# A change to a kernel

A Trainium2 kernel in raw Bass. Each change is traced through the code before it is run; then its result is given, and at the end why.

## The inputs

From the reference program:

~~~python
D_MODEL = 1024
BATCH = 1
SEQ = 256
DEPTH = 2
DEC_BATCH = 8
DEC_SEQ = 1
PAST_LEN = 2048
PAGE_SIZE = 128
N_A = DEPTH // 2
N_B = DEPTH - N_A
PLE_DIM = 256
CONV_W = 31
N_HEADS = 16
QK_NOPE = 64
QK_ROPE = 32
V_HEAD = 64
Q_LORA = 384
KV_LORA = 256
ROPE_THETA = 10000.0
SCALE = 1.0 / math.sqrt(QK_NOPE + QK_ROPE)
N_GROUPS = 4
EXPERTS_PER_GROUP = 8
N_EXPERTS = N_GROUPS * EXPERTS_PER_GROUP
TOP_K = 2
EXPERT_FF = 512
MOE_BLOCK = 128
Q_BLOCK = 128
EPS = 1e-6
kernel_name = 'yoco_conformer_mla_hmoe_step'
~~~

The reference program's inputs, by name, type and shape:

~~~text
x_prompt: float32 [1, 256, 1024]
x_sample: float32 [8, 1, 1024]
cache_conv: float32 [1, 8, 30, 1024]
cache_latent: float32 [160, 128, 256]
cache_kpe: float32 [160, 128, 32]
page_table: int32 [8, 16]
p_prompt: float32 [2, 1, 256, 256]
p_sample: float32 [2, 8, 1, 256]
g_mix: float32 [2, 1024]
g_ffn: float32 [2, 1024]
g_ple: float32 [2, 1024]
g_final: float32 [1024]
conv_w_in: float32 [1, 1024, 2048]
conv_b_in: float32 [1, 2048]
conv_w_dw: float32 [1, 31, 1024]
conv_b_dw: float32 [1, 1024]
conv_ln_g: float32 [1, 1024]
conv_ln_b: float32 [1, 1024]
conv_w_out: float32 [1, 1024, 1024]
conv_b_out: float32 [1, 1024]
g_kv_in: float32 [1024]
w_dkv: float32 [1024, 256]
g_kv_lat: float32 [256]
w_kr: float32 [1024, 32]
w_uk: float32 [256, 16, 64]
w_uv: float32 [256, 16, 64]
w_dq: float32 [1, 1024, 384]
g_q_lat: float32 [1, 384]
w_uq: float32 [1, 384, 1536]
w_o: float32 [1, 1024, 1024]
w_group: float32 [2, 1024, 4]
b_group: float32 [2, 4]
w_inner: float32 [2, 1024, 4, 8]
b_inner: float32 [2, 4, 8]
w_exp_gate: float32 [2, 32, 1024, 512]
w_exp_up: float32 [2, 32, 1024, 512]
w_exp_down: float32 [2, 32, 512, 1024]
w_ple_gate: float32 [2, 1024, 1024]
b_ple_gate: float32 [2, 1024]
w_ple_proj: float32 [2, 256, 1024]
~~~

## The kernel

This version passes the check below. Parts that the changes do not touch are left out, as marked.

~~~python
from contextlib import ExitStack
import concourse.bass as bass
from concourse import mybir
import numpy as np
F32 = mybir.dt.float32
BF16 = mybir.dt.bfloat16
I32 = mybir.dt.int32
U32 = mybir.dt.uint32
ALU = mybir.AluOpType
ACT = mybir.ActivationFunctionType
AX = mybir.AxisListType
P = 128
D = 1024
DC = D // P
SEQ = 256
NB = 8
T = SEQ + NB
# ... lines 18 to 25 left out
QL, KL = 384, 256
# ... lines 27 to 30 left out
TOPK = 2
# ... lines 32 to 35 left out
SLOT = 32
MAX_OVER = T * TOPK // SLOT
MOST_MORE = (T - 1) // SLOT
PER = P // SLOT
OCT = 8
WIDE = OCT * SLOT
# ... lines 42 to 46 left out
DOUBLES = 4
BEFORE, BETWEEN = 3, 5
ORDER = []
for _p in range(E):
    _k, _r = divmod(_p - FIXED - BEFORE, BETWEEN + 1)
    ORDER += [_p] * (2 if _r == 0 and 0 <= _k < DOUBLES else 1)
TURNS = len(ORDER)
FIRST = [ORDER.index(_p) for _p in range(E)]
LAST = [TURNS - 1 - ORDER[::-1].index(_p) for _p in range(E)]
CUT = E - PER
QUADS = TURNS // PER
# ... lines 58 to 63 left out
SHIFT = SEQ + PER * (STEPS - 1)
NEG = -1e30
CONST = {}
_at = 0
# ... lines 68 to 74 stand in the diff
VEC = {"g_mix": 0, "g_ffn": 16, "g_ple": 32, "g_final": 48, "b_in": 56, "b_dw": 72, "ln_g": 80, "ln_b": 88,
       "b_out": 96, "g_kv_in": 104, "b_ple": 112, "g_lat": 128, "g_q": 128 + KC}
NVEC = 128 + KC + QC
def constants():
    c = np.zeros((P, NCONST), np.float32)
    def put(name, rows, value):
        a, n = CONST[name]
        c[rows, a:a + n] = value
    i = np.arange(P)
    put("ident", slice(None), np.eye(P))
    put("before", slice(None), i[:, None] < i[None, :])
    diagonal = np.where(i[None, :] <= i[:, None], 0.0, NEG)
    put("mask", slice(None), np.concatenate([diagonal, np.zeros((P, P)), diagonal], axis=1))
# ... lines 88 to 92 left out
    both = np.concatenate([cos, cos, -sin, sin], axis=0)
    put("rope", slice(0, 64), both)
    put("rope", slice(64, 128), both)
    put("iota", slice(None), np.arange(WIDE)[None, :])
    put("steps", slice(None), SLOT * np.arange(1, 9)[None, :])
    put("valid", slice(None), np.stack([i < n for _, n in TILES], axis=1))
    put("heads", slice(None), (i[:, None] % 32) == np.arange(H)[None, :])
    put("own", slice(0, NB), (i[None, :] // H) == np.arange(NB)[:, None])
    put("sub", slice(None), (i % 8)[:, None])
# ... lines 102 to 107 stand in the diff
class Names:
    pass
class Count:
    def __init__(self, ctx, nc, name):
        self.sem = ctx.enter_context(nc.semaphore(name))
        self.base = 0
    def at(self, n):
        return self.base + n
    def ended(self, n):
        self.base += n
def setup_state(nc, ctx):
# ... lines 119 to 126 left out
    s.hT = sb("hT", [P, DC, T])
# ... lines 128 to 137 left out
    s.ps = ctx.enter_context(nc.psum_tensor("ps", [P, 8, 512], F32))
# ... lines 139 to 151 left out
    s.down_done = Count(ctx, nc, "down_done")
# ... lines 153 to 155 left out
    s.added = Count(ctx, nc, "added")
    s.comb_mm = Count(ctx, nc, "comb_mm")
    s.y_act = Count(ctx, nc, "y_act")
    s.y_dve = Count(ctx, nc, "y_dve")
    s.g_ready = Count(ctx, nc, "g_ready")
    s.g_half = Count(ctx, nc, "g_half")
# ... lines 162 to 196 left out
    s.ple_out = Count(ctx, nc, "ple_out")
# ... lines 198 to 232 left out
    for layer in range(2):
# ... lines 234 to 237 left out
        ov.comb_mm, ov.added = sem("ov_comb_mm", layer), sem("ov_added", layer)
        ov.sel_half, ov.sel_ready = sem("ov_sel_half", layer), sem("ov_sel_ready", layer)
        ov.xs_mm, ov.xs_out = sem("ov_xs_mm", layer), sem("ov_xs_out", layer)
        ov.g_half, ov.g_ready = sem("ov_g_half", layer), sem("ov_g_ready", layer)
# ... lines 242 to 248 left out
def col(s, name, rows=slice(None)):
    a, n = CONST[name]
    return s.const[rows, a:a + n]
# ... lines 252 to 259 left out
def turn(pe, s, g, pieces, banks=4):
    if g >= banks:
        sem = (s.turned_out_dve, s.turned_out_act)[g % 2]
        pe.wait_ge(sem.sem, (g - banks) // 2 + 1)
    for src, at in pieces:
# ... lines 265 to 267 left out
        last = pe.transpose(s.ps[0:m, 8 - banks + g % banks, at:at + n], src, col(s, "ident", slice(0, n))[:, 0:n])
    last.then_inc(s.turned.sem, 1)
def turned_copy(nc, engine, s, g, copies, banks=4, on_act=None):
    on_act = g % 2 == 1 if on_act is None else on_act
    engine.wait_ge(s.turned.sem, g + 1)
    bank = s.ps[:, 8 - banks + g % banks, :]
    for dst, src in copies:
        if not on_act:
            last = nc.vector.tensor_copy(dst, src(bank))
        else:
            last = nc.scalar.copy(dst, src(bank))
    last.then_inc((s.turned_out_dve, s.turned_out_act)[g % 2].sem, 1)
def cols_of(m, n, at=0):
# ... lines 281 to 334 left out
def conv_stage(nc, s, io, ctxT):
    with ExitStack() as ctx:
# ... lines 337 to 340 left out
        rows = sb("tap_rows", [P, D])
# ... lines 342 to 344 left out
        tap_rows, tail, last_rows = rows[0:CW, :], rows[0:CTX, :], late[0:NB, :]
# ... lines 346 to 361 left out
        norm = rms_norm(nc, s, s.hT, s.uT, VEC["g_mix"], squares)
# ... lines 363 to 367 left out
        for c in chunk:
            first.append(([(xin[0:n, i, c * P:(c + 1) * P], t0) for i, (t0, n) in enumerate(TILES)],
                          [(s.hT[:, c, :], cols_of(P, T))]))
# ... lines 371 to 379 left out
        for i in range(2):
            for k in range(PLE // P):
                side.append(([(pin[0:n, i, j, k * P:(k + 1) * P], t0) for j, (t0, n) in enumerate(TILES)],
# ... lines 383 to 388 left out
        with nc.Block() as block:
            @block.sync
            def _(sp):
                sp.dma_start(col(s, "ident"), io["constants"][:, 0:P]).then_inc(s.ident_in.sem, 16)
# ... lines 393 to 428 left out
            def _(pe):
# ... lines 430 to 455 left out
                for m in range(DC):
# ... lines 457 to 472 left out
                    for k in side_after.get(m, ()):
# ... lines 474 to 487 left out
            def _(act):
# ... lines 489 to 491 left out
                def diagonal(i):
                    c = pe_chunks[i]
                    for q in range(PER):
                        for j in range(STEPS):
                            done = nc.scalar.activation(diag[:, i, q, j, :], col(s, "fold"), ACT.Copy,
                                                        scale=moved[:, q, c, PER * j:PER * j + 1])
                    done.then_inc(s.conv_diag_act.sem, 1)
                def move(i, some):
                    c = pe_chunks[i]
                    act.wait_ge(s.conv_z.sem, s.conv_z.at(c + 1))
                    for p, q in some:
                        done = nc.scalar.copy(copies_of[SLOT * p:SLOT * (p + 1), i, q, 0:SHIFT],
# ... lines 504 to 527 left out
                for k in range(1, len(first), 2):
                    turned_copy(nc, act, s, g0 + k, first[k][1])
                    if k < DC:
                        act.wait_ge(s.turned_out_act.sem, (g0 + k + 1) // 2)
                        c = chunk[k]
                        nc.scalar.activation(squares[:, c, :], s.hT[:, c, :], ACT.Square).then_inc(s.squares_act.sem, 1)
                act.wait_ge(s.turned_out_dve.sem, DC // 2 + 1)
                for c in range(0, DC, 2):
                    nc.scalar.activation(raw[:, c, :], s.hT[:, c, :], ACT.Copy, scale=gain(c)).then_inc(s.raw_act.sem, 1)
# ... lines 537 to 540 left out
                for p, q in blocks:
                    done = nc.scalar.copy(moved[SLOT * p:SLOT * (p + 1), q, :, 0:CW - p],
# ... lines 543 to 583 left out
            def _(dve):
                link = chained(dve, s.dve)
                V = nc.vector
                def diagonal(i):
                    c = pe_chunks[i]
                    for q in range(PER):
                        done = V.tensor_tensor(
                            diag[:, i, q],
                            col(s, "fold").rearrange("p (a m) -> p a m", a=1).broadcast_to([P, STEPS, SLOT]),
# ... lines 593 to 613 left out
                for c in range(1, DC, 2):
                    V.tensor_scalar(raw[:, c, :], s.hT[:, c, :], gain(c), None, ALU.mult).then_inc(s.raw_dve.sem, 1)
# ... lines 616 to 694 left out
        def mean_and_squares(pe):
# ... lines 696 to 702 left out
            for k, (pieces, _) in enumerate(ends):
# ... lines 704 to 706 left out
        def silu(act):
# ... lines 708 to 717 left out
            for k, (_, copies) in enumerate(ends):
# ... lines 719 to 746 left out
def project_residual(nc, s, layer, squares, w, xT, kc, bias=None, before=None, ready=None, on_act=None, on_dve=None,
                     on_sync=None):
    with nc.Block() as block:
# ... lines 750 to 752 left out
        def _(act):
# ... lines 754 to 756 left out
            for c in range(DC - 1):
                act.wait_ge(s.proj_out.sem, s.proj_out.at(c + 1))
                nc.scalar.activation(squares[:, c, :], s.hT[:, c, :], ACT.Square).then_inc(s.squared.sem, 1)
# ... lines 760 to 776 left out
        def _(dve):
            if on_dve is not None:
                on_dve(dve)
            for m in range(DC):
                dve.wait_ge(s.proj_mm.sem, s.proj_mm.at(m + 1))
                if bias is None:
                    add = nc.vector.tensor_tensor(s.hT[:, m, :], s.ps[:, m % 2, 0:T], s.hT[:, m, :], ALU.add)
                else:
                    add = nc.vector.scalar_tensor_tensor(out=s.hT[:, m, :], in0=s.ps[:, m % 2, 0:T],
                                                         scalar=s.vec[:, bias + m:bias + m + 1], in1=s.hT[:, m, :],
# ... lines 787 to 798 left out
def routed(pe, s, layer, c):
    return pe.matmul(s.ps[0:G + E, 2, 0:T], s.router[:, layer, c, :], s.hT[:, c, :], start=(c == 0), stop=(c == DC - 1))
# ... lines 801 to 809 left out
def load_up(engine, s, io, slot, index, sem):
    up = up_view(s, slot)
    for a, w in enumerate((io["w_exp_gate"], io["w_exp_up"])):
# ... lines 813 to 823 left out
def expert_up(pe, s, up, xT, bank, ready=None):
# ... lines 825 to 838 left out
def route_stage(nc, s, io, layer, m):
    with ExitStack() as ctx:
        def sb(name, shape, dt=F32):
            return ctx.enter_context(nc.sbuf_tensor(f"{name}{layer}", shape, dt))
        rows = m.u_rows
        later, owner = sb("later", [1, MAX_OVER, E]), sb("owner", [1, MAX_OVER])
# ... lines 845 to 867 left out
        passed, four = sb("passed", [P, free, DOUBLES]), sb("four", [P, free])
# ... lines 869 to 877 left out
        square = rows[:, 0, 0:T]
        g0 = s.groups
        groups = []
        for i, (t0, n) in enumerate(TILES):
            for half in range(2):
                dst = rows[0:n, i, :].rearrange("t (c p) -> t c p", c=DC)[:, :, 64 * half:64 * half + 64]
                groups.append(([(s.hT[:, c, t0:t0 + n], (c % 4) * P) for c in range(4 * half, 4 * half + 4)],
# ... lines 885 to 891 left out
        def busy(pe, n):
            for k in range(n):
                pe.matmul(s.ps[:, 3, 0:T], s.ones[:], s.hT[:, k % DC, :], start=True, stop=True)
        with nc.Block() as block:
# ... lines 896 to 899 left out
            def _(pe):
# ... lines 901 to 903 left out
                for i, (t0, n) in enumerate(TILES):
# ... lines 905 to 907 left out
                for i, (t0, n) in enumerate(TILES):
                    last = pe.transpose(s.ps[0:n, 0, 64 * i:64 * i + G + E], logitsT[:, t0:t0 + n],
                                        col(s, "ident", slice(0, G + E))[:, 0:G + E])
# ... lines 911 to 935 left out
            def _(act):
                nc.scalar.activation(square, s.hT[:, DC - 1, :], ACT.Square).then_inc(s.squared.sem, 1)
# ... lines 938 to 956 left out
            def _(dve):
# ... lines 958 to 964 left out
                V.tensor_copy(counting[:, 1, :], col(s, "before"))
                V.memset(L[:], 0.0)
                V.tensor_copy(turn_of[:, 0:FIXED], col(s, "iota")[:, 0:FIXED])
# ... lines 968 to 974 left out
                for i, (t0, n) in enumerate(TILES):
# ... lines 976 to 989 left out
                link(V.tensor_tensor(pick[:], gsel[:].rearrange("p (t a) -> p t a", a=1).broadcast_to([P, 3, G]),
                                     col(s, "iota")[:, 0:G].rearrange("p (a g) -> p a g", a=1)
# ... lines 992 to 1014 left out
                for k in range(2):
                    last = V.tensor_tensor(A[:, k], ei[:, k, :].rearrange("p (t a) -> p t a", a=1)
                                           .broadcast_to([P, 3, E]),
                                           col(s, "iota")[:, 0:E].rearrange("p (a e) -> p a e", a=1)
                                           .broadcast_to([P, 3, E]), ALU.is_equal)
                link(last)
                link(V.tensor_tensor(A[:], A[:], col(s, "valid").rearrange("p (k t a) -> p k t a", k=1, a=1)
# ... lines 1022 to 1036 left out
                link(V.scalar_tensor_tensor(out=order[:], in0=col(s, "iota")[:, 0:free], scalar=n_heavy, in1=heavy_end[:],
# ... lines 1038 to 1043 left out
                link(V.tensor_tensor(passed[:], order[:].rearrange("p (e a) -> p e a", a=1)
                                     .broadcast_to([P, free, DOUBLES]),
                                     col(s, "double_from").rearrange("p (a k) -> p a k", a=1)
                                     .broadcast_to([P, free, DOUBLES]), ALU.is_ge))
                V.tensor_scalar(room[:, FIXED:E], order[:], float(DOUBLES), float(SLOT), ALU.is_lt, ALU.mult)
                link(V.tensor_reduce(turn_of[:, FIXED:E], passed[:], AX.X, ALU.add))
                V.scalar_tensor_tensor(out=four[:], in0=order[:], scalar=float(DOUBLES), in1=four[:],
# ... lines 1051 to 1053 left out
                link(V.scalar_tensor_tensor(out=turn_of[:, FIXED:E], in0=turn_of[:, FIXED:E],
                                            scalar=float(FIXED - DOUBLES), in1=four[:], op0=ALU.add, op1=ALU.add))
# ... lines 1056 to 1070 left out
                link(V.scalar_tensor_tensor(out=row[:], in0=beyond[:], scalar=float(SLOT * (TURNS + MAX_OVER)),
                                            in1=slot[:], op0=ALU.mult, op1=ALU.add))
                link(V.tensor_tensor(m.rel[:, 0:6], row[:].rearrange("p k t -> p (k t)"),
                                     col(s, "group_at")[:, 0:1].broadcast_to([P, 6]), ALU.subtract))
                halves = select(nc, s, m.sel[:, :, P:WIDE], m.rel, 0, P)
                link(next(halves))
                next(halves).then_inc(s.sel_ready.sem, 1)
                link(V.scalar_tensor_tensor(out=who[:], in0=turn_of[:, FIXED:E], scalar=col(s, "slot_of")[:, 0:1],
                                            in1=col(s, "iota")[:, FIXED:E], op0=ALU.is_equal, op1=ALU.mult))
                link(V.tensor_reduce(m.turns_f[:], who[:], AX.X, ALU.add))
                V.tensor_copy(m.turns[:], m.turns_f[:])
                link(V.tensor_tensor(cmp[:], cnt[:].rearrange("p (e a) -> p e a", a=1).broadcast_to([P, E, 8]),
                                     col(s, "steps").rearrange("p (a k) -> p a k", a=1).broadcast_to([P, E, 8]),
                                     ALU.is_gt))
                V.scalar_tensor_tensor(out=heavy[:], in0=order[:], scalar=float(DOUBLES), in1=heavy[:],
# ... lines 1086 to 1090 left out
                link(V.tensor_scalar(later_at[:], later_at[:], float(SLOT), float(SLOT * (TURNS - 1)), ALU.mult, ALU.add))
# ... lines 1092 to 1100 left out
                link(V.tensor_tensor(m.rel[:].rearrange("p (g n) -> p g n", n=6),
                                     row[:].rearrange("p k (a t) -> p a (k t)", a=1)
                                     .broadcast_to([P, GROUPS + 3, 6]),
                                     col(s, "group_at").rearrange("p (g a) -> p g a", a=1)
                                     .broadcast_to([P, GROUPS + 3, 6]), ALU.subtract))
                link(V.tensor_tensor(later[:], col(s, "iota", slice(0, 1))[:, 0:MAX_OVER]
                                     .rearrange("p (q a) -> p q a", a=1).broadcast_to([1, MAX_OVER, E]),
                                     over_end[0:1, :].rearrange("p (a e) -> p a e", a=1)
                                     .broadcast_to([1, MAX_OVER, E]), ALU.is_ge))
                link(V.tensor_reduce(owner[:], later[:], AX.X, ALU.add))
                V.tensor_scalar(m.over[0:1, 1:1 + MAX_OVER], owner[:], float(E - 1), None, ALU.min)
# ... lines 1112 to 1124 left out
def select(nc, s, sel, rel, at, first=0):
    n = sel.shape[2]
    slots = col(s, "iota")[:, first:first + n]
    for i in range(3):
        last = nc.vector.tensor_scalar(sel[:, i, :], slots, rel[:, bass.ds(at + i, 1)], None, ALU.is_equal)
    yield last
    for i in range(3):
        last = nc.vector.scalar_tensor_tensor(out=sel[:, i, :], in0=slots, scalar=rel[:, bass.ds(at + 3 + i, 1)],
                                              in1=sel[:, i, :], op0=ALU.is_equal, op1=ALU.add)
    yield last
def weigh(nc, m, rows, parts, slot_of):
    for k in range(TOPK):
        last = nc.vector.scalar_tensor_tensor(out=parts[0:rows, k, :], in0=m.wide[0:rows, 1, k, :], scalar=slot_of,
                                              in1=m.wide[0:rows, 0, k, :], op0=ALU.is_equal, op1=ALU.mult)
    yield last
    yield nc.vector.tensor_tensor(parts[0:rows, 0, :], parts[0:rows, 0, :], parts[0:rows, 1, :], ALU.add)
# ... lines 1141 to 1144 left out
def dispatched(pe, s, m, f, bank, at=0):
    for c in (2 * f, 2 * f + 1):
        for t, (_, rows) in enumerate(TILES):
            last = pe.matmul(s.ps[:, bank, (c % 2) * WIDE + at:(c % 2 + 1) * WIDE], rows_of(m, t, c),
                             m.sel[0:rows, t, at:WIDE], start=(t == 0), stop=(t == 2))
    return last
def dispatch_copy(copy, s, layer, xT, f, bank, at=0):
    for c in (2 * f, 2 * f + 1):
        last = copy(xT[:, c, at:WIDE], s.ps[:, bank, (c % 2) * WIDE + at:(c % 2 + 1) * WIDE],
# ... lines 1154 to 1159 left out
def experts_stage(nc, s, io, layer, m):
    with ExitStack() as ctx:
# ... lines 1162 to 1169 left out
        share = sb("share", [P, TOPK, T])
        more_share = sb("more_share", [P, TOPK, T])
        diag = y[:, 1, 0:TOPK * 3 * P].rearrange("p (k i t) -> p k i t", k=TOPK, i=3)
        ov = m.ov
        q4 = D // PER
        pairs = DC // 2
# ... lines 1176 to 1181 stand in the diff
                return None
            f = e if i == 0 else j - 1
            return (i + 1, f) if 0 <= f < pairs else None
        def expert_at(engine, p):
# ... lines 1186 to 1191 left out
        def overflow(engine):
            return engine.value_load(m.over[0:1, 0:1], min_val=0, max_val=MAX_OVER)
        def blocks_of(engine, n, block, quad_begins=None, quad_ends=None, after=None):
# ... lines 1195 to 1201 left out
            def quad(b):
                with engine.If(n > PER * b):
# ... lines 1204 to 1208 left out
                    if b + 1 < MAX_OVER // PER:
                        quad(b + 1)
            quad(0)
        with nc.Block() as block:
            @block.sync
            def _(sp):
# ... lines 1215 to 1228 left out
                def more(q):
                    if q + 1 < MAX_OVER:
# ... lines 1231 to 1257 left out
            def _(pe):
                def dispatch(i, f):
                    if f == 0:
                        pe.wait_ge(s.sel_ready.sem, s.sel_ready.at(i + 1))
                    pe.wait_ge(s.xs_out.sem, s.xs_out.at(i * pairs + f))
# ... lines 1263 to 1276 stand in the diff
                        pe.wait_ge(s.wide_out.sem, s.wide_out.at(n * TOPK))
                    for k in range(TOPK):
                        for i, (t0, rows) in enumerate(TILES):
                            last = pe.matmul(s.ps[:, 6 + k, t0:t0 + rows], s.ones[0:rows, :], diag[0:rows, k, i, 0:rows],
                                             start=True, stop=True)
                    last.then_inc(s.wide_mm.sem, 1)
                def more(q):
                    g, j = group_of(TURNS + q)
# ... lines 1285 to 1298 left out
                    if q == 0:
                        pe.wait_ge(s.y_dve.sem, s.y_dve.at(cut))
                        pe.wait_ge(s.y_act.sem, s.y_act.at(cut))
# ... lines 1302 to 1304 left out
                def combine_more(b):
                    pe.wait_ge(ov.g_ready, b + 1)
                    for c in range(DC):
                        if c >= 2:
                            pe.wait_ge(ov.added, DC * b + c - 1)
                        elif b == 0:
                            pe.wait_ge(s.added.sem, s.added.at(DC * (cut // PER - 1)))
                        pe.matmul(s.ps[:, 6 + c % 2, 0:T], y[:, late_half, c * P:(c + 1) * P], more_share[:, 0, :],
                                  start=True, stop=True).then_inc(ov.comb_mm, 1)
                    pe.wait_ge(ov.added, DC * (b + 1))
                def project(c):
                    if c == 0:
                        pe.wait_ge(s.ple_proj_in.sem, s.ple_proj_in.at(16))
                    else:
                        pe.wait_ge(s.ple_out.sem, s.ple_out.at(c))
                    for k in range(PLE // P):
                        last = pe.matmul(s.ps[:, 5, 0:T], ple_weights(s)[1][:, k, c * P:(c + 1) * P],
                                         s.pT[:, layer, k, :], start=(k == 0), stop=(k == PLE // P - 1))
                    last.then_inc(s.ple_mm.sem, 1)
                for e, p in enumerate(ORDER):
                    i, j = group_of(e)
                    quad = e // PER
# ... lines 1327 to 1332 stand in the diff
                    if j == 0:
                        pe.wait_ge(s.xs_out.sem, s.xs_out.at((i + 1) * pairs))
# ... lines 1335 to 1346 stand in the diff
                    if e == FIRST[p]:
                        pe.wait_ge(s.down_in[p % DOWNS].sem, down_at(p))
                    if e >= 2:
# ... lines 1350 to 1359 stand in the diff
                    return nc.scalar.activation(out, src, ACT.Copy, scale=gain)
                def out(i, f):
                    act.wait_ge(s.xs_mm.sem, s.xs_mm.at(i * pairs + f + 1))
                    dispatch_copy(gained, s, layer, xsT[i % 2], f, 5).then_inc(s.xs_out.sem, 1)
                def diagonal(source):
                    for k in range(TOPK):
                        for i, (_, rows) in enumerate(TILES):
                            last = nc.scalar.activation(diag[0:rows, k, i, 0:rows],
                                                        col(s, "ident", slice(0, rows))[:, 0:rows], ACT.Copy,
                                                        scale=source[0:rows, k, i:i + 1])
                    last.then_inc(s.diag_ready.sem, 1)
                def widened(n):
                    act.wait_ge(s.wide_mm.sem, s.wide_mm.at(n + 1))
                    for k in range(TOPK):
# ... lines 1374 to 1379 stand in the diff
                                              s.ps[SLOT * g:SLOT * (g + 1), 3 + e % 2, 0:q4])
                    last.then_inc(s.y_act.sem, 1)
                def more(q):
                    act.wait_ge(ov.up, q + 1)
                    nc.scalar.activation(act_out[:], s.ps[:, 0, 0:P], ACT.Silu).then_inc(ov.acted, 1)
                def projected(c):
                    act.wait_ge(s.ple_mm.sem, s.ple_mm.at(c + 1))
                    nc.scalar.copy(m.proj[:, c, :], s.ps[:, 5, 0:T]).then_inc(s.ple_out.sem, 1)
                for e in range(TURNS):
                    if e == cut:
                        blocks_of(act, overflow(act), more)
                    act.wait_ge(s.up_done.sem, s.up_done.at(e + 1))
# ... lines 1392 to 1399 stand in the diff
                        widened(0)
                        diagonal(m.row)
# ... lines 1402 to 1411 stand in the diff
            @block.vector
            def _(dve):
                V = nc.vector
                def add(quad, c):
                    dve.wait_ge(s.comb_mm.sem, s.comb_mm.at(quad * DC + c + 1))
                    V.tensor_tensor(s.hT[:, c, :], s.ps[:, 6 + c % 2, 0:T], s.hT[:, c, :], ALU.add)\
                        .then_inc(s.added.sem, 1)
                def choose(i):
                    dve.wait_ge(s.xs_mm.sem, s.xs_mm.at(i * pairs))
                    halves = select(nc, s, m.sel[:, :, :], m.rel, i * TOPK * 3)
                    next(halves).then_inc(s.sel_half.sem, 1)
                    dve.wait_ge(s.sel_half.sem, s.sel_half.at(i))
# ... lines 1424 to 1429 stand in the diff
                                             s.ps[SLOT * g:SLOT * (g + 1), 3 + e % 2, 0:q4])
                    last.then_inc(s.y_dve.sem, 1)
                def gained(out, src, gain):
                    return V.tensor_scalar(out, src, gain, None, ALU.mult)
                def weigh_more(b):
                    halves = weigh(nc, m, P, more_share, col(s, "over_of")[:, b:b + 1])
                    next(halves).then_inc(ov.g_half, 1)
                    dve.wait_ge(ov.g_half, b + 1)
                    next(halves).then_inc(ov.g_ready, 1)
                def more(q):
                    g, j = group_of(TURNS + q)
                    if j == 0:
# ... lines 1442 to 1446 left out
                        halves = select(nc, s, m.sel[:, :, :], m.rel, g * TOPK * 3)
                        next(halves).then_inc(ov.sel_half, 1)
                        dve.wait_ge(ov.sel_half, b + 1)
                        next(halves).then_inc(ov.sel_ready, 1)
# ... lines 1451 to 1459 left out
                    for g in range(PER):
                        last = V.tensor_copy(y[a:a + SLOT, late_half, g * q4:(g + 1) * q4],
                                             s.ps[SLOT * g:SLOT * (g + 1), 3, 0:q4])
                    last.then_inc(ov.y_ready, 1)
                def add_more(b):
                    for c in range(DC):
# ... lines 1466 to 1471 stand in the diff
                    quad = e // PER
                    if e == cut:
                        blocks_of(dve, overflow(dve), more, weigh_more, add_more)
                    dve.wait_ge(s.acted.sem, s.acted.at(e + 1))
                    V.tensor_tensor(hid[:], act_out[:], s.ps[:, e % 2, P:2 * P], ALU.mult).then_inc(s.gated.sem, 1)
# ... lines 1477 to 1496 stand in the diff
            s.down_in[k].ended(16 * len(range(k, E, DOWNS)))
        for c in (s.up_done, s.gated, s.acted, s.h_ready, s.down_done, s.y_dve, s.y_act):
            c.ended(TURNS)
        s.xs_mm.ended(pairs * (GROUPS + 1))
# ... lines 1501 to 1510 stand in the diff
        s.gained.ended(DC)
        s.diag_ready.ended(2)
        s.wide_mm.ended(2)
        s.wide_out.ended(2 * TOPK)
def moe(nc, s, io, layer, on_sync=None):
    with ExitStack() as ctx:
# ... lines 1517 to 1520 left out
        m.over = sb("over", [1, 1 + MAX_OVER], I32)
# ... lines 1522 to 1544 left out
def ple_stage(nc, s, io, layer, m, on_sync=None):
# ... lines 1546 to 1549 left out
    with ExitStack() as ctx:
# ... lines 1551 to 1557 left out
        with nc.Block() as block:
# ... lines 1559 to 1561 left out
            def _(pe):
# ... lines 1563 to 1569 left out
                def sum_of(rows, start, stop):
                    return pe.matmul(s.ps[:, sums, 0:T], s.ones[:], rows, start=start, stop=stop)
                def turn_rows(c):
                    for i, (t0, n) in enumerate(TILES[0:2]):
                        pe.transpose(s.ps[0:n, 4 + 2 * i + c // 4, (c % 4) * P:(c % 4 + 1) * P],
                                     v.latent_in[:, c, t0:t0 + n], col(s, "ident"))
                    if c == 4:
                        pe.wait_ge(s.rows_out.sem, s.rows_out.at(1))
                    pe.transpose(s.ps[0:NB, 3, (c % 4) * P:(c % 4 + 1) * P], v.latent_in[:, c, SEQ:T],
                                 col(s, "ident")).then_inc(s.rows_turned.sem, 1)
# ... lines 1580 to 1597 left out
                if last:
                    pe.wait_ge(s.rooted.sem, s.rooted.at(2))
                    for i, (t0, n) in enumerate(TILES):
                        turned = pe.transpose(s.ps[0:n, 0, i * P:(i + 1) * P], s.rstd[:, t0:t0 + n], col(s, "ident"))
                    turned.then_inc(s.pe.sem, 1)
            @block.scalar
            def _(act):
                for c in range(DC):
                    nc.scalar.activation(v.squares[:, c, :], s.hT[:, c, :], ACT.Square).then_inc(s.squares_act.sem, 1)
                act.wait_ge(s.sums.sem, s.sums.at(1))
                root(nc, s, s.rstd, sums, D).then_inc(s.rooted.sem, 1)
                for c in range(DC):
# ... lines 1610 to 1614 left out
                    for at, dst in gains:
                        gained = nc.scalar.activation(dst[:, c, :], s.hT[:, c, :], ACT.Copy,
                                                      scale=s.vec[:, at + c:at + c + 1])
                    gained.then_inc(s.gained.sem, 1)
                    if last and c == 4:
                        act.wait_ge(s.rows_turned.sem, s.rows_turned.at(4))
                        nc.scalar.copy(y[0:NB, 2, 0:512], s.ps[0:NB, 3, :]).then_inc(s.rows_out.sem, 1)
# ... lines 1622 to 1632 left out
            def _(dve):
                V = nc.vector
                link = chained(dve, s.dve)
                def square(c):
                    dve.wait_ge(s.proj_out.sem, s.proj_out.at(c + 1))
                    return V.tensor_tensor(v.squares[:, c, :], s.hT[:, c, :], s.hT[:, c, :], ALU.mult)
# ... lines 1639 to 1647 left out
                for c in range(DC):
# ... lines 1649 to 1660 left out
                    V.tensor_tensor(s.hT[:, c, :], s.hT[:, c, :], gate[:, c % 2, :], ALU.add)\
# ... lines 1662 to 1702 left out
    at = [0]
    def part(slot, k, n):
        a = at[0]
        at[0] = a + k * n
# ... lines 1707 to 1711 left out
    at[0] = 0
    w.uq = part(1, QC, H * P)
    w.uv = part(1, KC, H * VH)
    at[0] = 0
# ... lines 1716 to 1730 left out
def dense(pe, s, bank, w, a, m, xT, kc, cols=slice(0, T), ready=None):
# ... lines 1732 to 1737 left out
def chunked(nc, s, steps, on_act=None, on_pool=None, on_sync=None, act_results={}):
    with_act = sorted(act_results)
    n_jobs = sum(kind == "job" for kind, *_ in steps)
    with nc.Block() as block:
# ... lines 1742 to 1753 left out
        def _(pe):
            n = 0
            for kind, work, *_ in steps:
                if kind == "pe":
                    work(pe)
                elif kind == "job":
# ... lines 1760 to 1766 left out
        def _(dve):
            link = chained(dve, s.dve)
            n = 0
            for kind, work, *result in steps:
                if kind == "dve":
                    work(dve)
                elif kind == "job":
# ... lines 1774 to 1783 left out
def mla_stage(nc, s, io):
    w = attention_weights(s)
    with ExitStack() as ctx:
# ... lines 1787 to 1796 left out
        at = [0]
        def part(rows, *shape):
# ... lines 1799 to 1802 left out
            return s.w_ple[0:rows, :, :].rearrange("p k n -> p (k n)")[:, a:a + n]\
                .rearrange(split, **dict(zip(names[1:], shape[1:])))
# ... lines 1805 to 1810 left out
        V = up_room(s, 0)[:, CACHE:a], up_room(s, 1)[:, CACHE:a]
        scores = up_room(s, 0)[:, UP - 3 * P:UP], up_room(s, 1)[:, a:a + 3 * P]
        rope = CONST["rope"][0]
        def roped(dst, bank, at, width=T, per_token=None):
# ... lines 1815 to 1847 left out
        def pool_part(pool):
# ... lines 1849 to 1855 left out
            link(G_.tensor_scalar(pagesf[:], pagesf[:], 8.0, col(s, "sub"), ALU.mult, ALU.add))
# ... lines 1857 to 1906 left out
        def keys(j):
# ... lines 1908 to 1910 left out
            return ("job", lambda pe, b: dense(pe, s, b, w.uk, j * P, P, cT, KC, slice(0, SEQ)), result)
# ... lines 1912 to 1920 left out
        def queries_act(act):
            query_norm.squares_on_act()
            query_norm.root_on_act(act)
            nc.scalar.copy(KT[NOPE:NOPE + ROPE, :, :],
                           kpe[:, 0:SEQ].rearrange("p (a t) -> p a t", a=1).broadcast_to([ROPE, H, SEQ]))
        chunked(nc, s, [("dve", lambda dve: query_norm.squares_on_dve()),
# ... lines 1927 to 1930 left out
                act_results={H // 2 + h: lambda bank, h=h: nc.scalar.copy(QT[0:NOPE, h, :], bank[0:NOPE, 0:T])
                             for h in range(H)})
        early.close()
        rows = sb("latent_rows", [P, 3, KL], prompt)
# ... lines 1935 to 1944 left out
        for i, (t0, n) in enumerate(TILES):
            groups.append(([(cT[:, c, t0:t0 + n], c * P) for c in range(KC)],
                           [(rows[0:n, i, :], cols_of(n, KL))]))
        for i, (t0, n) in enumerate(TILES):
# ... lines 1949 to 1952 left out
        with nc.Block() as block:
            @block.sync
            def _(sp):
# ... lines 1956 to 1958 left out
                out = [(io["out_latent_prompt"][0].rearrange("(i p) c -> p i c", p=P), rows[:, 0:2, :]),
                       (io["out_kpe_prompt"][0].rearrange("(i p) c -> p i c", p=P), kpe_rows[:, 0:2, :]),
                       (io["out_latent_sample"].rearrange("b s c -> (b s) c"), rows[0:NB, 2, :]),
# ... lines 1962 to 1968 left out
            def _(pe):
                for k, (pieces, _) in enumerate(groups):
# ... lines 1971 to 1982 left out
            def _(act):
                for k, (_, copies) in enumerate(groups):
# ... lines 1985 to 1987 left out
            def _(dve):
# ... lines 1989 to 1993 left out
                for k, (_, copies) in enumerate(groups):
# ... lines 1995 to 1999 left out
                nc.vector.tensor_copy(c_new[:], rows[0:NB, 2, :])
# ... lines 2001 to 2037 left out
def attention(nc, s, io, QT, KT, V, ccT, qlat, qpe, caches, idx, top, total, ob, oT, probs, sc, qpe_of):
    with ExitStack() as ctx:
# ... lines 2040 to 2063 left out
        with nc.Block() as block:
# ... lines 2065 to 2218 left out
            def _(act):
# ... lines 2220 to 2233 left out
                def head_turned(h):
# ... lines 2235 to 2237 left out
                    nc.scalar.copy(pT[:, h % 2, :], s.ps[:, 4, 0:3 * P]).then_inc(s.head_pt.sem, 1)
# ... lines 2239 to 2262 left out
def sample_outputs(nc, s, io, w, cT, kpe, c_new, qlat, qpe, ob, top, total, oT):
    with ExitStack() as ctx:
# ... lines 2265 to 2274 left out
        with nc.Block() as block:
# ... lines 2276 to 2280 left out
            def _(pe):
# ... lines 2282 to 2289 left out
                pe.transpose(s.ps[:, 2, 0:NB], alpha[:].rearrange("b g h -> b (g h)"),
                             col(s, "ident", slice(0, NB))[:, 0:NB]).then_inc(s.pe.sem, 1)
# ... lines 2292 to 2397 left out
~~~

## The check

Each version is built for the chip and then run in the instruction-level simulator with its race detector on. The run must end, and the outputs must be finite and agree with the reference within bounds. A version can fail by a data race, a semaphore race, a deadlock, NaN or inf, wrong values, a read of memory that it has not written, or a refusal by the build. The simulator fills memory that was never written with NaN and refuses most reads of bytes that still belong to an earlier tile.

## Change 1, to the kernel above

~~~diff
--- before.py
+++ after.py
@@ -68,7 +68,7 @@
 for _name, _n in (("ident", P), ("before", P), ("mask", 3 * P), ("rope", T), ("iota", WIDE), ("steps", 8),
                   ("valid", 3), ("heads", H), ("own", P), ("sub", 1), ("fold", SLOT), ("slot_of", QUADS),
                   ("group_at", GROUPS + 3),
-                  ("over_of", MAX_OVER // PER), ("double_from", DOUBLES)):
+                  ("over_of", MAX_OVER // PER), ("double_from", DOUBLES), ("strip_of", 1)):
     CONST[_name] = (_at, _n)
     _at += _n
 NCONST = _at
@@ -102,6 +102,7 @@
     put("slot_of", slice(None), P * np.arange(QUADS)[None, :] + i[:, None])
     put("group_at", slice(None), WIDE * np.arange(GROUPS + 3)[None, :] - P)
     put("over_of", slice(None), SLOT * TURNS + P * np.arange(MAX_OVER // PER)[None, :] + i[:, None])
+    put("strip_of", slice(None), (SLOT * (TURNS - 1) + i % SLOT)[:, None])
     put("double_from", slice(None), DOUBLES + BEFORE + BETWEEN * np.arange(DOUBLES)[None, :])
     put("fold", slice(None), (i % SLOT)[:, None] == np.arange(SLOT)[None, :])
     return c
@@ -1176,6 +1177,11 @@
         quads = QUADS
         cut = FIRST[CUT]
         late_half = (cut // PER) % 2
+        final = TURNS - 1
+        strip_half = (quads - 2) % 2
+        strip_order = [0, 2, 4, 6, 1, 3, 5, 7]
+        strip_bank = dict(zip(strip_order, (6, 7, 0, 2, 1, 3, 5, 4)))
+        thirds = {cut: (0, 1, 2), cut + 1: (3, 4, 5), cut + 2: (6, 7), cut + 3: ()}
         def fill_at(e):
             i, j = group_of(e)
             if i == GROUPS:
@@ -1263,14 +1269,27 @@
                     dispatched(pe, s, m, f, 5).then_inc(s.xs_mm.sem, 1)
                 def combine(quad, c):
                     if c == 0:
-                        pe.wait_ge(s.y_dve.sem, s.y_dve.at(PER * (quad + 1)))
-                        pe.wait_ge(s.y_act.sem, s.y_act.at(PER * (quad + 1)))
+                        filled = min(PER * (quad + 1), final)
+                        pe.wait_ge(s.y_dve.sem, s.y_dve.at(filled))
+                        pe.wait_ge(s.y_act.sem, s.y_act.at(filled))
                         pe.wait_ge(s.g_ready.sem, s.g_ready.at(quad + 1))
                     n = quad * DC + c
                     if n >= 2:
                         pe.wait_ge(s.added.sem, s.added.at(n - 1))
-                    pe.matmul(s.ps[:, 6 + c % 2, 0:T], y[:, quad % 2, c * P:(c + 1) * P], share[:, 0, :],
+                    rows = P if quad < quads - 1 else P - SLOT
+                    pe.matmul(s.ps[:, 6 + c % 2, 0:T], y[0:rows, quad % 2, c * P:(c + 1) * P], share[0:rows, 0, :],
                               start=True, stop=True).then_inc(s.comb_mm.sem, 1)
+                def combine_strips():
+                    pe.wait_ge(s.y_dve.sem, s.y_dve.at(TURNS))
+                    pe.wait_ge(s.y_act.sem, s.y_act.at(TURNS))
+                    pe.wait_ge(s.g_ready.sem, s.g_ready.at(quads + 1))
+                    pe.wait_ge(s.added.sem, s.added.at(quads * DC))
+                    pe.wait_ge(s.ple_out.sem, s.ple_out.at(DC))
+                    for c in strip_order:
+                        g = SLOT * (c // 2)
+                        a = (c % 2) * P
+                        pe.matmul(s.ps[:, strip_bank[c], 0:T], y[g:g + SLOT, strip_half, a:a + P],
+                                  more_share[g:g + SLOT, 0, :], start=True, stop=True).then_inc(s.comb_mm.sem, 1)
                 def widen(n):
                     pe.wait_ge(s.diag_ready.sem, s.diag_ready.at(n + 1))
                     if n:
@@ -1327,6 +1346,9 @@
                     if e == cut:
                         blocks_of(pe, overflow(pe), more, quad_ends=combine_more,
                                   after=lambda q: pe.wait_ge(ov.y_ready, q + 1))
+                    if e == final:
+                        for c in range(DC):
+                            combine(quads - 1, c)
                     if e == FIRST[p]:
                         pe.wait_ge(s.up_in[p % UPS].sem, up_at(p))
                     ready = None if e else (lambda k: pe.wait_ge(s.xs_out.sem, s.xs_out.at(k // 2 + 1)))
@@ -1335,12 +1357,12 @@
                     expert_up(pe, s, up_view(s, p), xsT[i % 2][:, :, SLOT * j:SLOT * (j + 1)], e % 2, ready)\
                         .then_inc(s.up_done.sem, 1)
                     if quad:
-                        for c in (2 * (e % PER), 2 * (e % PER) + 1):
+                        for c in thirds.get(e, (2 * (e % PER), 2 * (e % PER) + 1)):
                             combine(quad - 1, c)
                     if fill_at(e) is not None:
                         dispatch(*fill_at(e))
-                    if e >= cut:
-                        project(2 * (e - cut))
+                    for c in thirds.get(e, ())[:1]:
+                        project(c)
                     if e in (1, 2):
                         widen(e - 1)
                     pe.wait_ge(s.h_ready.sem, s.h_ready.at(e + 1))
@@ -1350,10 +1372,9 @@
                         pe.wait_ge(s.y_dve.sem, s.y_dve.at(e - 1))
                         pe.wait_ge(s.y_act.sem, s.y_act.at(e - 1))
                     expert_down(pe, s, down_view(s, p), hidT[:], 3 + e % 2).then_inc(s.down_done.sem, 1)
-                    if e >= cut:
-                        project(2 * (e - cut) + 1)
-                for c in range(DC):
-                    combine(quads - 1, c)
+                    for c in thirds.get(e, ())[1:]:
+                        project(c)
+                combine_strips()
             @block.scalar
             def _(act):
                 def gained(out, src, gain):
@@ -1374,6 +1395,9 @@
                         nc.scalar.copy(m.wide[:, n, k, :], s.ps[:, 6 + k, 0:T]).then_inc(s.wide_out.sem, 1)
                 def copy_out(e):
                     act.wait_ge(s.down_done.sem, s.down_done.at(e + 1))
+                    if e == final:
+                        nc.scalar.copy(y[64:P, strip_half, 0:q4], s.ps[64:P, 3 + e % 2, 0:q4]).then_inc(s.y_act.sem, 1)
+                        return
                     a = SLOT * (e % PER)
                     for g in (2, 3):
                         last = nc.scalar.copy(y[a:a + SLOT, (e // PER) % 2, g * q4:(g + 1) * q4],
@@ -1392,8 +1416,8 @@
                     nc.scalar.activation(act_out[:], s.ps[:, e % 2, 0:P], ACT.Silu).then_inc(s.acted.sem, 1)
                     if fill_at(e) is not None:
                         out(*fill_at(e))
-                    if e >= cut:
-                        projected(2 * (e - cut))
+                    for c in thirds.get(e, ())[:1]:
+                        projected(c)
                     if e == 0:
                         diagonal(m.gates)
                     elif e == 1:
@@ -1402,10 +1426,10 @@
                     elif e == 2:
                         widened(1)
                     copy_out(e)
-                    if e >= cut:
-                        projected(2 * (e - cut) + 1)
-                for c in range(DC):
-                    act.wait_ge(s.added.sem, s.added.at(DC * (quads - 1) + c + 1))
+                    for c in thirds.get(e, ())[1:]:
+                        projected(c)
+                for n, c in enumerate(strip_order):
+                    act.wait_ge(s.added.sem, s.added.at(DC * quads + n + 1))
                     gain = VEC["g_ple"] + DC * layer + c
                     nc.scalar.activation(s.uT[:, c, :], s.hT[:, c, :], ACT.Copy, scale=s.vec[:, gain:gain + 1])\
                         .then_inc(s.gained.sem, 1)
@@ -1424,6 +1448,9 @@
                     next(halves).then_inc(s.sel_ready.sem, 1)
                 def copy_out(e):
                     dve.wait_ge(s.down_done.sem, s.down_done.at(e + 1))
+                    if e == final:
+                        V.tensor_copy(y[0:64, strip_half, 0:q4], s.ps[0:64, 3 + e % 2, 0:q4]).then_inc(s.y_dve.sem, 1)
+                        return
                     a = SLOT * (e % PER)
                     for g in (0, 1):
                         last = V.tensor_copy(y[a:a + SLOT, (e // PER) % 2, g * q4:(g + 1) * q4],
@@ -1466,6 +1493,11 @@
                         dve.wait_ge(ov.comb_mm, DC * b + c + 1)
                         V.tensor_tensor(s.hT[:, c, :], s.ps[:, 6 + c % 2, 0:T], s.hT[:, c, :], ALU.add)\
                             .then_inc(ov.added, 1)
+                def weighed(out, slots, n):
+                    halves = weigh(nc, m, P, out, slots)
+                    next(halves).then_inc(s.g_half.sem, 1)
+                    dve.wait_ge(s.g_half.sem, s.g_half.at(n + 1))
+                    next(halves).then_inc(s.g_ready.sem, 1)
                 choose(1)
                 for e in range(TURNS):
                     i, j = group_of(e)
@@ -1477,20 +1509,24 @@
                     dve.wait_ge(s.gated.sem, s.gated.at(e + 1))
                     turn_hidden(nc, hid, hidT).then_inc(s.h_ready.sem, 1)
                     if quad:
-                        for c in (2 * (e % PER), 2 * (e % PER) + 1):
+                        for c in thirds.get(e, (2 * (e % PER), 2 * (e % PER) + 1)):
                             add(quad - 1, c)
                     if j == 0 and i < GROUPS:
                         choose(i + 1)
-                    if e % PER == PER - 1:
+                    if e == final:
+                        weighed(more_share, col(s, "strip_of"), quads)
+                    elif e % PER == PER - 1 or e == final - 1:
                         if quad == 0:
                             dve.wait_ge(s.wide_out.sem, s.wide_out.at(2 * TOPK))
-                        halves = weigh(nc, m, P, share, col(s, "slot_of")[:, quad:quad + 1])
-                        next(halves).then_inc(s.g_half.sem, 1)
-                        dve.wait_ge(s.g_half.sem, s.g_half.at(quad + 1))
-                        next(halves).then_inc(s.g_ready.sem, 1)
+                        weighed(share, col(s, "slot_of")[:, quad:quad + 1], quad)
                     copy_out(e)
-                for c in range(DC):
-                    add(quads - 1, c)
+                    if e == final - 1:
+                        for c in range(DC):
+                            add(quads - 1, c)
+                for n, c in enumerate(strip_order):
+                    dve.wait_ge(s.comb_mm.sem, s.comb_mm.at(quads * DC + n + 1))
+                    V.tensor_tensor(s.hT[:, c, :], s.ps[:, strip_bank[c], 0:T], s.hT[:, c, :], ALU.add)\
+                        .then_inc(s.added.sem, 1)
         for k in range(UPS):
             s.up_in[k].ended(32 * len(range(k, E, UPS)))
         for k in range(DOWNS):
@@ -1501,10 +1537,10 @@
         s.xs_out.ended(pairs * (GROUPS + 1))
         s.sel_half.ended(GROUPS)
         s.sel_ready.ended(GROUPS + 1)
-        s.g_half.ended(quads)
-        s.g_ready.ended(quads)
-        s.comb_mm.ended(DC * quads)
-        s.added.ended(DC * quads)
+        s.g_half.ended(quads + 1)
+        s.g_ready.ended(quads + 1)
+        s.comb_mm.ended(DC * (quads + 1))
+        s.added.ended(DC * (quads + 1))
         s.ple_mm.ended(DC)
         s.ple_out.ended(DC)
         s.ple_proj_in.ended(16)
~~~

### Trace

1. The diff, hunk by hunk.
- `CONST` gains `strip_of`, one column, appended last. `constants()` fills it with `SLOT * (TURNS - 1) + i % SLOT`.
- New names: `final`, `strip_half`, `strip_order`, `strip_bank`, `thirds`.
- PE `combine`: wait counts capped at `final`, last quad reads 96 rows. New `combine_strips` uses all eight banks, `more_share` and a `y` half.
- PE loop: `combine(quads - 1, c)` moves to the start of the final turn; `thirds` schedules quad 7's combines and the projections (bank 5).
- ACT: strip form of `copy_out(final)`, `thirds` for `projected`, `uT` loop in strip order.
- DVE: strip form of `copy_out(final)`, `weighed`, last-quad adds after turn 34, strip adds.
- Ends: `g_half`, `g_ready`, `comb_mm` and `added` count one more round.

2. Numbers. E = 32, PER = 4, four doubles, so TURNS = 36, quads = 9, CUT = 28. The removed `project(2 * (e - cut) + 1)` had to reach 7 at turn 35, so cut = 32. Then final = 35 and `strip_half` = 7 % 2 = 1. Quad 8 lives in half 0, and `late_half` = 0. `thirds` is 32:(0,1,2), 33:(3,4,5), 34:(6,7), 35:(). Every c appears once.

3. Constant. `put("strip_of", ...)` writes a [128,1] value over one column. Its value is 1120 + i % 32, the slots of turn 35, repeated in each quadrant. The old `slot_of` for quad 8 gave 1024 + i, so rows 96..127 were 1120..1151: the same slots. The table grows four bytes per partition; the SBUF total cannot be formed from the printed lines.

4. Strip layout. The old copy took `s.ps[SLOT * g:SLOT * (g + 1), 3 + e % 2, 0:q4]` to columns `g * q4`. Thus PSUM quadrant g holds model columns 256g to 256g+255. The new copies move bank 4 straight: DVE partitions 0..63, ACT 64..127, 256 columns. For c = 5, g = 64 and a = 128, giving columns 512+128 = 640 = 5*128. For c = 7, g = 96 and a = 128, giving 896. The mapping is right. All 128 rows by 256 columns are written before the read.

5. Does the strip write hit `y` half 1 while quad 7 is still being read? PE issues combine(7,6) and combine(7,7) at turn 34, ahead of down 35. Both copiers first wait `down_done.at(36)`. Matmuls complete in program order as the Trainium skill's TensorE page states, so those reads are over.

6. Quad 8 combine at turn 35. `filled = min(36, 35)` = 35, so copies of turns 0..34 have landed: rows 0..95 of half 0. The matmul reads only `y[0:rows...]` with rows = 96 and `share[0:rows, 0, :]`. No stale row 96..127 enters. `g_ready.at(9)` comes from `weighed(share, ..., 8)` at e = 34, where e == final - 1.

7. Is `share` overwritten before quad 7 finishes with it? At e = 34 DVE runs add(7,6) and add(7,7), each waiting its `comb_mm`, and only then weighs. comb_mm 64 covers every quad 7 matmul. Closed.

8. `more_share`. The overflow block reads it at cut; DVE's `add_more` waits `ov.comb_mm`, and those waits precede turn 35's rewrite in DVE order. `weighed(more_share, ..., 9)` waits `g_half.at(10)` between its halves, covering the same-engine read-after-write. PE waits `g_ready.at(10)`. Totals: nine quads plus one is ten, matching `ended(quads + 1)`.

9. Deadlock at turns 32 and 33. PE combine(7,2), n = 58, waits added 57, which is add(7,0). DVE does it at e = 32 after the hidden turn, which needs only up_done 33, already signalled. PE project(1) and project(2) follow down 32; project(2) waits ple_out 2, given by ACT `projected(1)` after `copy_out(32)`, which needs down_done 33. At 33, combine(7,5) waits added 60, which is add(7,3). That needs acted 34, up_done 34 and ACT past `projected(2)`, whose ple_mm 3 PE has issued.

10. Turns 34 and 35. PE: combine(7,6), (7,7), project(6), down 34, project(7). ACT: `projected(6)`, `copy_out(34)`, `projected(7)`, the same order. DVE: weigh, `copy_out(34)` giving y_dve 35, then add(8,0..7). PE combine(8,0), n = 64, waits y_dve 35, y_act 35 and added 63; later ones wait added up to 70. DVE is standing in exactly those adds. Only afterwards does up 35 issue, and DVE turn 35 waits for it through ACT. No circle.

11. End. PE waits y_dve 36, y_act 36, g_ready 10, added 72 and ple_out 8. DVE supplies added 72 before turn 35, and g_ready 10 and y_dve 36 in turn 35. Strip adds wait comb_mm 73..80 in `strip_order`; PE issues in that order. ACT waits added 73..80 and scales the matching c.

12. Banks of the strips: 6, 7, 0, 2, 1, 3, 5, 4, all distinct.
- 6 and 7: last readers are the quad 8 adds, closed by added 72.
- 0 and 1: ACT and DVE reads precede `h_ready` 35 and 36, which PE has waited on.
- 3 and 4: the y waits at 36.
- 5: ple_out 8.
- 2: no printed line of this stage's turns reads it; some overflow lines are left out, but PE's overflow path waits `ov.y_ready` and `ov.added`.

Different row tiles of one mode may not write one bank and quadrant at once; each strip has its own bank, so that hazard is absent. DVE reads a bank only after its own comb_mm increment.

13. hT on DVE: does a strip add read hT[:, c] before add(8,c) has landed? Issue order alone would not protect it. The strip's comb_mm follows PE's wait on added 72, so the DVE write has completed. For add(8,0), combine n = 64 waited added 63, beyond add(7,0)'s 57.

14. Legality. The strip lhsT is [32,128] and rhs [32,264], both starting at partition g in {0,32,64,96}; the same page allows these row starts. Output is 264 fp32, 1056 bytes, inside a bank. The 96-row matmul starts at 0. The copies start at 0 and 64 with 64 rows. In bank 4 ACT uses quadrants 2 and 3 and DVE 0 and 1, so they do not collide. `strip_of` is a [P,1] scalar.

15. Projections. c = 2 and c = 5 run a turn earlier, still after `ple_proj_in`, with bank 5 guarded by ple_out. `fill_at` leans on left-out lines; by the group offsets turns 28..35 are the last group, and the old code already projected into bank 5 in all of 32..35. Whether `m.proj` aliases another buffer is in left-out lines.

16. Weighing: counts, layout, banks and waits all close. The riskiest new access is the strip matmuls' use of all eight banks, closed by `pe.wait_ge(s.added.sem, s.added.at(quads * DC))` and its neighbours. Residual risk is a builder refusal of row start 96 or an unseen alias. The forecast is a pass.

Verdict before the run: it passes the check (chance of passing: 86 in 100).

### Result

The version passed the check. It also gave the right result on a Trainium2 chip.

## Why change 1 passed

A near version failed with a data race:

~~~text
PsumBankConflict: PSUM bank conflict (core 0): Activation READ(ps) and the earlier DVE READ(ps) both use PSUM bank 4, partitions 0-31, and nothing orders them: the earlier instruction is DVE instruction #589 and engine Activation is only synchronized with DVE instructions through #585.
Prior Instruction I-7913 : DVE TensorCopy wait:S[down_done]>=36 out=[dt.float32@y0_set+1024:[[2048, 128], [1, 128]]] in=[dt.float32@ps_set+2048:[[4096, 128], [1, 128]]]  update:S[y_dve]++1
Current Instruction I-7074 : ACT TensorCopy wait:S[down_done]>=36 out=[dt.float32@y0_set+1152:[[2048, 128], [1, 128]]] in=[dt.float32@ps_set+2176:[[4096, 128], [1, 128]]]  update:S[y_act]++1
~~~

From that version to this one:

~~~diff
--- before.py
+++ after.py
@@ -1397,5 +1397,5 @@
                     act.wait_ge(s.down_done.sem, s.down_done.at(e + 1))
                     if e == final:
-                        nc.scalar.copy(y[:, strip_half, P:2 * P], s.ps[:, 3 + e % 2, P:2 * P]).then_inc(s.y_act.sem, 1)
+                        nc.scalar.copy(y[64:P, strip_half, 0:q4], s.ps[64:P, 3 + e % 2, 0:q4]).then_inc(s.y_act.sem, 1)
                         return
                     a = SLOT * (e % PER)
@@ -1450,5 +1450,5 @@
                     dve.wait_ge(s.down_done.sem, s.down_done.at(e + 1))
                     if e == final:
-                        V.tensor_copy(y[:, strip_half, 0:P], s.ps[:, 3 + e % 2, 0:P]).then_inc(s.y_dve.sem, 1)
+                        V.tensor_copy(y[0:64, strip_half, 0:q4], s.ps[0:64, 3 + e % 2, 0:q4]).then_inc(s.y_dve.sem, 1)
                         return
                     a = SLOT * (e % PER)
~~~

The tightest place is the last turn's output in PSUM bank 4 (`3 + e % 2` with e = 35). DVE and ACT both empty it after the same wait, `down_done` >= 36, and nothing orders one against the other. They stay apart by partition: `s.ps[0:64, 3 + e % 2, 0:q4]` on DVE takes quadrants 0 and 1, and `s.ps[64:P, 3 + e % 2, 0:q4]` on ACT takes quadrants 2 and 3.

The near version split by column instead. DVE read `s.ps[:, 3 + e % 2, 0:P]` and ACT read `P:2 * P`, both over 128 partitions. The message names that pair, at ps offsets 2048 and 2176, meeting in bank 4 on partitions 0-31, with ACT synchronized with DVE only through #585 while the read is #589. Disjoint columns did not help. The rule is in the message and in the Trainium skill's PSUM page: two engines conflict per bank and 32-partition quadrant, reads against reads included.

Both splits fill the same 128 by 256 region of `y`. `combine_strips` waits for `s.y_dve.at(TURNS)` and `s.y_act.at(TURNS)` before reading it, so only the sharing of the source differs. The near version on a chip is not run; the PSUM page measured such read pairs raising the collision error and mostly returning wrong data.

The trace in hindsight. The forecast was right. Step 14 decided the point that the near version broke: in bank 4 ACT takes quadrants 2 and 3 and DVE 0 and 1. Step 4 supplied the partition and column ranges, and steps 12 and 13 closed bank reuse and the `hT` read-after-write. On recounting, one step is wrong in a detail: step 15 says that c = 2 and c = 5 run a turn earlier, but the old code projected 2 and 3 at turn 33, 4 and 5 at 34, and 6 and 7 at 35, so c = 2, 4, 5, 6 and 7 all move a turn earlier. Each still waits for its `ple_out`, so the verdict does not change. The recount gives 36 turns, 9 quads, 72 ordinary adds and 80 with the strips, `g_ready` 10, and 264 fp32 = 1056 bytes.

Step 2's 32 for `cut`, step 12's bank 2, and step 15's `fill_at` and `m.proj` leaned on left-out lines. The result settles that the build accepts a row start of 96 and that no alias or bank 2 use broke the checked run. The separate chip run gave the right result.

To carry over. When a change splits one PSUM bank's copy-out between ScalarE and VectorE with no order between them, check that the two partition ranges share no 32-partition quadrant; disjoint columns are not enough, even for two reads.
